# A change to a kernel

A Trainium2 kernel in raw Bass. Each change is traced through the code before it is run; then its result is given, and at the end why.

## The inputs

From the reference program:

~~~python
D_MODEL = 1024
BATCH = 1
SEQ = 256
DEPTH = 2
N_HEADS = 16
HEAD_DIM = D_MODEL // N_HEADS
N_KV_HEADS = 4
GROUP = N_HEADS // N_KV_HEADS
ROT_DIM = HEAD_DIM // 4
ROPE_THETA = 500000.0
WINDOW = 128
BLOCK = 128
CONV_WIDTH = D_MODEL
CONV_K = 3
D_FF = -(-8 * D_MODEL // (3 * 256)) * 256
Q_W = N_HEADS * HEAD_DIM
KV_W = N_KV_HEADS * HEAD_DIM
IN_COLS = Q_W + 2 * KV_W + 3 * CONV_WIDTH + 2 * D_MODEL
RMS_EPS = 1e-6
NEG_INF = -1e30
CHUNK = 64
N_A_LAYERS = DEPTH // 2
N_B_LAYERS = DEPTH - N_A_LAYERS
EPS = 1e-6
MA_HEADS = 8
MA_QK = 64
MA_V = D_MODEL // MA_HEADS
MA_CONV = 4
MA_QK_COLS = 2 * MA_HEADS * MA_QK
MA_PROJ = MA_QK_COLS + 2 * D_MODEL + 2 * MA_HEADS
SB_HEADS = 16
SB_DIM = D_MODEL // SB_HEADS
SB_BLOCK = 128
PEER_HEADS = 8
PEER_NKEYS = 128
PEER_EXPERTS = PEER_NKEYS * PEER_NKEYS
PEER_QDIM = 256
PEER_TOPK = 16
PEER_BLOCK = 128
_drawn_inputs = setup_inputs
def setup_inputs(seed=0):
    out = dict(first_inputs(seed))
    for name, value in second_inputs(seed + 1).items():
        if name != "x":
            out[name + "_2"] = value
    return out
def setup_inputs(seed=0):
    import zlib
    import numpy as np
    out = dict(_drawn_inputs(seed))
    spreads = {}
    factors = {'attn_sink': 8.0,
     'ada_b_2': 8.0,
     'norm_mix_g_2': 8.0,
     'norm_ffn_g_2': 8.0,
     'ma_hnorm_g_2': 8.0,
     'kv_ada_b_2': 8.0,
     'kv_norm_g_2': 8.0,
     'k_norm_g_2': 8.0,
     'sb_q_norm_g_2': 8.0}
    for name, (base, spread) in spreads.items():
        noise = np.random.default_rng([zlib.crc32(name.encode()), seed]).standard_normal(out[name].shape)
        drawn = base * np.exp(spread * noise) if base else spread * noise
        out[name] = __import__('jax').numpy.asarray(drawn.astype(out[name].dtype))
    for name, factor in factors.items():
        out[name] = (out[name] * factor).astype(out[name].dtype)
    return out
~~~

## The kernel

This version passes the check below. Parts that the changes do not touch are left out, as marked.

~~~python
import math
from contextlib import ExitStack
import numpy as np
import concourse.bass as bass
from concourse import mybir
F32 = mybir.dt.float32
F32R = mybir.dt.float32r
I32 = mybir.dt.int32
U32 = mybir.dt.uint32
ALU = mybir.AluOpType
ACT = mybir.ActivationFunctionType
AX = mybir.AxisListType
# ... lines 13 to 15 left out
NT = SEQ // P
# ... lines 17 to 53 left out
PEER_HEADS, NKEYS, TOPK = 8, 128, 16
# ... lines 55 to 66 left out
ROW = [EIGHTS[q] if q < len(EIGHTS) else TEN[(q - len(EIGHTS)) % PLACES] for q in range(DEPTH * NT * PICKS)]
EARLIER = [[p for p in range(max(0, q - PLACES), q) if ROW[p] == ROW[q]][-1:] for q in range(len(ROW))]
TURN = [ROW[:q + 1].count(ROW[q]) for q in range(len(ROW))]
PART = 2
LAST = DEPTH * NT * PICKS - 1
PAIRED = LAST + 1 - PART
DIAGS = 16
HALF_TILE = P // 2
SIDES_FIRST = [(0,), (1, 2), (3,), (4, 5), (6, 7)]
SIDES_LATER = [(0, 1), (2, 3), (4, 5), (6, 7)]
CHOSEN = [[e * TOPK + k for es in (SIDES_LATER if tt else SIDES_FIRST) for k in range(TOPK) for e in es] for tt in range(DEPTH * NT)]
SIDE = [c // TOPK % 2 for tile in CHOSEN for c in tile]
FIRST_OF_SIDE = [tt * PICKS + SIDE[tt * PICKS:(tt + 1) * PICKS].index(s) for tt in range(DEPTH * NT) for s in range(2)]
LAST_OF_SIDE = [(tt + 1) * PICKS - 1 - SIDE[tt * PICKS:(tt + 1) * PICKS][::-1].index(s) for tt in range(DEPTH * NT) for s in range(2)]
CORE = 4
CHOICES = [[(0, 0, 1), (0, 1, 4), (0, 4, 8)], [(0, 0, 8)], [(1, 0, 4), (1, 4, 8)], [(1, 0, 4), (1, 4, 8)]]
CHOICES_BEFORE = [0, 3, 4, 6, 8]
def counted(first, steps):
    out = []
    for name, n in steps:
        first += n
        out.append((name, first))
    return dict(out)
QUERIES_BY = ((0, 0), (0, 1), (1, 0), (0, 2), (0, 3), (1, 2), (1, 1), (1, 3))
KEYS_BEFORE = (1, 2, 4, 8)
CHOICE_WORK = (6, 6, 8, 8, 8, 8, 6, 6, 8, 8, 5, 5, 5, 5, 6, 6, 6, 6, 5, 5, 6, 6, 3, 9, 9, 9, 9, 9, 9, 2)
SECOND_BEST = 21
def choice(name, n, calls=1, quiet=0):
    whole, done, out = calls * sum(CHOICE_WORK) - quiet, -quiet, []
    for i, w in enumerate(calls * CHOICE_WORK):
        out.append(((name, i), n * max(0, done + w) // whole - n * max(0, done) // whole))
        done += w
    return out
# ... lines 100 to 109 stand in the diff
    return k if k == PICKS else max(0, (k - 1) // PART * PART)
S2 = DEPTH * SLOTS_A
N_MIX, N_FFN, N_KV, LCONV = 0, 2 * KC, 4 * KC, 5 * KC
NCOL2 = 5 * KC + LSTM_CONV * KC
PEER_A_UNITS = 8 + 8 + 8 + 2
LSTM_A_UNITS = 6 + 4 + LSTM_HEADS + 4
# ... lines 116 to 121 stand in the diff
PLAN = [counted(0, choice("part", 13, 1, sum(CHOICE_WORK) // 4) + [("between", 7)] + choice("rest", 25) + [("late", 13)] + choice("choose", 50)),
        plan_of(0), plan_of(1), counted(0, [("first", 2)] + choice("late", 40))]
assert max(max(p.values()) for p in PLAN) <= PICKS
BEGINS = [[min(p for p in range(PICKS) if h0 <= CHOSEN[tt][p] // TOPK < h1) for _, h0, h1 in CHOICES[tt]] for tt in range(DEPTH * NT)]
STICK_FULL = [DEPTH * A_UNITS + LSTM_A_UNITS + PEER_A_UNITS + TILE_A_UNITS * t + 11 for t in range(NT)]
def build(nc, ins, out):
    ctx = ExitStack()
    with ctx:
        def sem(name):
            return ctx.enter_context(nc.semaphore(name))
        def psum(name):
            return ctx.enter_context(nc.psum_tensor(name, [P, 512], F32))
        def sb(name, shape, dt=F32, stack=ctx):
            return stack.enter_context(nc.sbuf_tensor(name, shape, dt))
        def twice(name, shape, stack=ctx):
            with ExitStack() as once:
                plain = sb(name, shape, F32, once)
            return plain, sb(name + "_r", shape, F32R, stack)
        ident = sb("ident", [P, P])
        halves = sb("halves", [P, HALF_TILE])
        x = sb("x", [P, NT, D])
        normed = ExitStack()
        xn = sb("xn", [P, NT, D], F32, normed)
        normed.close()
        flo_b = sb("flo_b", [P, KC, SEQ], F32R)
        hT, hT_r = twice("hT", [P, KC, SEQ])
        wring, wring_r = twice("wring", [P, B, KC, COLS])
        adac = sb("adac", [P, ADA_CHUNKS])
        adal = sb("adal", [P, ADA_LAYER])
        cols2 = sb("cols2", [P, NCOL2])
        adab = sb("adab", [P, ADA_CHUNKS])
        rsb = sb("rsb", [P, 32])
# ... lines 154 to 245 left out
        sc = se("sc", [P, 2 * PEER_HEADS, NKEYS])
# ... lines 247 to 271 left out
        qpt = cand[:, :, :].rearrange("p h (a n) -> p (h a) n", a=2)
        def sk(name, shape, dt=F32):
            return sb(name, shape, dt)
        after = sk("after", [P, P])
# ... lines 276 to 286 left out
        ls, ex = pair_in(sc, 0), pair_in(sc, 1)
# ... lines 288 to 302 left out
        pa_full, pa_free = sem("pa_full"), sem("pa_free")
# ... lines 304 to 349 left out
        qp_ready, sc_ready, chosen = sem("qp_ready"), sem("sc_ready"), sem("chosen")
# ... lines 351 to 462 left out
        def _(pe):
# ... lines 464 to 532 left out
            def bank_a():
                u = na[0]
                na[0] += 1
                pe.wait_ge(pa_free, u + 1)
                return pa[u % 2]
            def idle_products(n):
                pe.wait_ge(pa_free, na[0] + 2)
# ... lines 540 to 544 left out
            for l in range(DEPTH):
# ... lines 546 to 569 left out
                for t in range(NT):
                    for i in (Q_S, Q_S + 1):
# ... lines 572 to 582 left out
                        m.then_inc(pa_full, 1)
                banks = [bank_a(), bank_a()]
                for n in (2 * KV_S, 2 * KV_S + 1):
                    split(n)
                    for t in range(NT):
                        m = rows_product(banks[t], n, tile_of(x_hi, t), tile_of(x_lo, t))
                        if n % 2:
                            m.then_inc(pa_full, 1)
                    half_done(n)
                for n in range(2 * CB_S, 2 * CC_S):
                    col_unit(bank_a(), n, x_hi, x_lo, pa_full)
                pe.wait_ge(rope_done, l + 1)
                for j in range(KC // 2):
# ... lines 596 to 602 left out
                    m.then_inc(pa_full, 1)
                for j in range(KV_HEADS // 2):
# ... lines 605 to 608 left out
                    m.then_inc(pa_full, 1)
# ... lines 610 to 639 left out
                for s in range(16):
# ... lines 641 to 643 left out
                    else:
                        col_unit(bank_a(), n, x_hi, x_lo, pa_full)
# ... lines 646 to 661 left out
                for j in range(KC // 2):
# ... lines 663 to 666 left out
                    m.then_inc(pa_full, 1)
# ... lines 668 to 683 left out
                def down_product(n, t):
# ... lines 685 to 687 left out
                    cut = slice(t * P, (t + 1) * P)
                    for k in range(nk):
                        for q, (f, w) in enumerate(((fhi[:, k0 + k, cut], w_hi), (fhi[:, k0 + k, cut], w_lo), (flo(k0 + k)[:, cut], w_hi))):
# ... lines 691 to 743 left out
                def first_columns():
# ... lines 745 to 749 left out
                    m.then_inc(pa_full, 1)
# ... lines 751 to 787 left out
            def gate_row_half(c0, half):
# ... lines 789 to 793 left out
                m.then_inc(pa_full, 1)
# ... lines 795 to 797 left out
            def experts_first():
# ... lines 799 to 801 left out
                def queries(t, j, after_column=lambda c: None):
# ... lines 803 to 806 left out
                    for c in range(4):
# ... lines 808 to 810 left out
                        if c == 3:
                            i.then_inc(pa_full, 1)
                            owed[0] += t
                            settle()
                        after_column(c)
                def keys(t, q4):
                    pe.wait_ge(qp_ready, QUERIES_BY.index((t, q4)) + 1)
                    key_bank(lambda hp, cut: qp[t][:, hp, cut], q4)
# ... lines 819 to 829 left out
                def divided_queries(t, j):
                    queries(t, j, lambda c: weighted(0, EARLY_COLUMNS[t, j][c], False))
# ... lines 832 to 848 left out
                keys(0, 0)
                queries(0, 1)
                rows_back(0)
                keys(0, 1)
                pe.wait_ge(thT_ready, 2)
                queries(1, 0)
                divided_queries(0, 2)
                keys(0, 2)
                divided_queries(0, 3)
                keys(0, 3)
                divided_queries(1, 2)
                divided_queries(1, 1)
                weighted(0, ROWS_BACK, False)
                rows_back(1)
                divided_queries(1, 3)
                for q4 in range(4):
                    weighted(0, EARLY_KEYS[q4], False)
                    keys(1, q4)
                for k, (_, c) in zip(EARLY_GATES, LATE_ROWS):
                    weighted(0, k, False)
                    gate_row(c * KC)
            def rows_back(t):
                for s in range(2):
                    cut = slice(t * P + s * HALF_TILE, t * P + (s + 1) * HALF_TILE)
                    for half in range(2):
                        b = bank_a()
                        for i in range(4):
                            for a in range(2):
                                m = nc.tensor.matmul(b[a * HALF_TILE:(a + 1) * HALF_TILE, i * P:(i + 1) * P], hT[:, 4 * half + i, cut], ident[:, :],
                                                     start=True, stop=True)
                        m.then_inc(pa_full, 1)
            def key_bank(q, q4):
                b = bank_a()
                for i in range(4):
                    s, half = i // 2, i % 2
                    cut = slice(s * HALF_TILE, (s + 1) * HALF_TILE)
                    for a in range(2):
# ... lines 886 to 894 stand in the diff
                    b = bank_a()
                    for m in (2 * j, 2 * j + 1):
                        if t == 0:
                            pe.wait_ge(whi_ready, DEPTH * HALVES + m + 1)
                            if m == 2:
                                norm_transposes(DEPTH, 0, 1, bank_d, pd_full)
                        arrived = (lambda k: None) if m else lambda k, t=t: k % 4 == 0 and pe.wait_ge(hT_ready, 8 * DEPTH + 2 * t + k // 4 + 1)
                        lower_there = (lambda m=m: split(m)) if t == 0 else lambda: None
                        i = rows_product_late(b, m, tile_of(x_hi, t), tile_of(x_lo, t), arrived, lower_there)
                        if t:
                            half_done(m)
                    i.then_inc(pa_full, 1)
            for m in range(4, 8):
                split(m)
                b = bank_d()
                for c in range(2):
                    i = columns_product(b, m, c, seq_of(x_hi), seq_of(x_lo))
                i.then_inc(pd_full, 1)
                half_done(m)
            pe.wait_ge(wg_ready, 1)
            for g in range(2):
                for k in range(KC):
                    for q, (w, h) in enumerate(((wg_hi, x_hi), (wg_hi, x_lo), (wg_lo, x_hi))):
                        m = mm(pr[0][0:LSTM_HEADS, g * SEQ:(g + 1) * SEQ], w[:, k, g * LSTM_HEADS:(g + 1) * LSTM_HEADS], seq_of(h)(k),
                               k == 0 and q == 0, k == KC - 1 and q == 2)
            m.then_inc(if_full, 1)
            gate_bank = []
            def gate_piece(p, part=None):
                m, t = 8 + p // 2, p % NT
                if part != 1:
                    if t == 0:
                        split(m)
# ... lines 927 to 960 left out
            def lstm_values(h):
# ... lines 962 to 966 left out
                nc.tensor.matmul(b[:, n:2 * n], Pl[:, h % 2, 2 * P:3 * P], vaug[:, 1, h, :], start=False, stop=True).then_inc(pa_full, 1)
# ... lines 968 to 980 left out
            def y_columns(t):
                for half in range(2):
# ... lines 983 to 987 left out
                    m.then_inc(pa_full, 1)
# ... lines 989 to 991 left out
            def weighted(tt, k, late=True):
                until = tt * PICKS + (multiplied(k) if late else k)
                while multiplied_rows[0] < until:
                    q = multiplied_rows[0]
                    both = q + 1 < min(until, PAIRED) and SIDE[q] != SIDE[q + 1]
                    multiplied_rows[0] += 2 if both else 1
                    if q % PICKS == 0 and tt:
                        pe.wait_ge(sums_read, tt)
                    pe.wait_ge(diag_ready, multiplied_rows[0])
                    for half in range(2):
                        for p in range(q, multiplied_rows[0]):
                            side = slice(SIDE[p] * HALF_TILE, (SIDE[p] + 1) * HALF_TILE)
                            m = nc.tensor.matmul(pr[half][side, :], diag[:, p % DIAGS, :], row(p)[:, D + half * 512:D + (half + 1) * 512],
                                                 start=p in FIRST_OF_SIDE, stop=p in LAST_OF_SIDE)
                            if half:
                                m.then_inc(rows_free, 1)
                            elif p == LAST:
                                m.then_inc(sums_full, 1)
                if k == PICKS:
                    pe.drain().then_inc(sums_full, 1)
            def weights2(m):
                pe.wait_ge(w2_in[m % R2], 16 * (m // R2 + 1))
            def used2():
                pe.drain().then_inc(w2_free, 1)
            def tile_rows(bank, full, m, src, halfway=lambda: None):
# ... lines 1017 to 1023 left out
                used2()
            def second_layer(t):
                m0, cut = t * SLOTS_T, slice(t * P, (t + 1) * P)
                tt, at = 1 + t, PLAN[1 + t]
                weighted(tt, at["norm"])
                pe.wait_ge(txn_ready, NT + 2 * t + 1)
                tile_columns(bank_d, pd_full, xn[:, t])
                weighted(tt, at["col1"])
                pe.wait_ge(thT_ready, NT + 2 * t + 1)
                for j in range(6):
                    src = hkT[:, :, :] if j < 4 else hT[:, :, cut]
                    tile_rows(bank_a, pa_full, m0 + j, lambda k: src[:, k, :])
                    weighted(tt, at["in", j])
                pe.wait_ge(sqk_ready, 2 * t + 1)
                tile_columns(bank_a, pa_full, krow)
                pe.wait_ge(sqk_ready, 2 * t + 2)
                tile_columns(bank_a, pa_full, qrow)
                weighted(tt, at["heads"])
# ... lines 1042 to 1065 left out
                    m.then_inc(cum_full, 1)
                held = []
                def stick_values(g):
                    n = g0 + g
                    if g == 0:
                        held.extend([bank_a(), bank_a()])
                    pe.wait_ge(a_exp, n + 1)
                    for i, h in enumerate(groups[g]):
                        c = slice((h % 8) * SB_DIM, (h % 8 + 1) * SB_DIM)
                        for s in range(ks):
                            a0 = (i * ks + s) * P
                            m = nc.tensor.matmul(held[h // 8][:, c], ex[:, n % 2, a0:a0 + P], vrow[:, s, h * SB_DIM:(h + 1) * SB_DIM],
                                                 start=(s == 0), stop=(s == ks - 1))
                    m.then_inc(pa_full if g in (len(groups) // 2 - 1, len(groups) - 1) else a_used, 1)
                z_scores(0)
                for i in range(len(groups) + 2):
                    if i + 1 < len(groups):
                        z_scores(i + 1)
                    if 1 <= i <= len(groups):
                        sums_after(i - 1)
                    weighted(tt, at["core", i] - CORE // 2, False)
                    if i >= 2:
                        stick_values(i - 2)
                    weighted(tt, at["core", i], False)
                pe.wait_ge(ty_rows, t + 1)
                tile_columns(bank_a, pa_full, xn[:, t])
                weighted(tt, at["o"])
                pe.wait_ge(tyT_ready, t + 1)
                for j in (6, 7):
                    tile_rows(bank_d, pd_full, m0 + j, lambda k: hT[:, k, cut],
                              lambda j=j: t and weighted(tt, at["mid"] - (2 if j == 6 else 0), False))
                weighted(tt, at["fnorm"])
                pe.wait_ge(txn_ready, NT + 2 * t + 2)
# ... lines 1099 to 1118 stand in the diff
            for t in range(NT):
                second_layer(t)
            weighted(3, PICKS)
        @block.scalar
        def _(act):
            act.sem_inc(pa_free, 2)
            def squares(e, t):
                act.wait_ge(x_ready, NT * e + t + 1)
                nc.scalar.activation(junk[:, :], x[:, t, :], ACT.Square, accum_out=ssx[:, t:t + 1])
                act.drain()
                nc.scalar.activation(rsx[:, t:t + 1], ssx[:, t:t + 1], ACT.Abs_reciprocal_sqrt, bias=EPS, scale=1.0 / D).then_inc(ss_ready, 1)
                act.drain()
            def cast_half(n):
                raw, hi = half_of(n, wring)
                nc.scalar.copy(hi, raw).then_inc(whi_ready, 1)
            act.wait_ge(c_in, 16)
            nc.scalar.activation(crow[:, :], crow[:, :], ACT.Silu).then_inc(c_ready, 1)
            na = [0]
            def take():
                u = na[0]
                na[0] += 1
                act.wait_ge(pa_full, u + 1)
                return pa[u % 2][:, :]
            def upper(l, n):
                act.wait_ge(half_used, l * HALVES + n + 1)
                i = n // 2
                if n % 2 == 0:
                    act.wait_ge(w_in_slot[i % R], landed_b(i) if l == DEPTH else l * LANDED_LAYER[i % R] + landed(i))
                cast_half(n)
            def tile_upper(l, n, t):
                for j in range(2):
                    c, cut = slice(4 * j, 4 * j + 4), slice(t * P, (t + 1) * P)
                    act.wait_ge(h_raw, 8 * l + 4 * n + 2 * t + j + 1)
                    nc.scalar.copy(hhi[:, c, cut] if n else x_hi[:, t, c, :], hT[:, c, cut]).then_inc(h_hi, 1)
            def tile_modulated(t):
# ... lines 1154 to 1160 left out
                for j in range(2):
                    c, cut = slice(4 * j, 4 * j + 4), slice(t * P, (t + 1) * P)
                    if j == 0:
                        act.wait_ge(h_raw, 8 * DEPTH + t + 1)
                    nc.scalar.copy(x_hi[:, t, c, :], hT[:, c, cut]).then_inc(h_hi, 1)
            def v_rows(j, t):
                nc.scalar.copy(vaug[:, t, 4 * j:4 * j + 4, 0:LSTM_V], take().rearrange("p (h v) -> p h v", v=LSTM_V)).then_inc(pa_free, 1)
# ... lines 1168 to 1176 left out
            for l in range(DEPTH):
# ... lines 1178 to 1190 left out
                for k, (t, c) in enumerate(((0, 0), (0, 1), (1, 0), (1, 1), (0, 2), (1, 2))):
                    if k >= 2:
                        upper(l, k + 2)
                    nc.scalar.copy(zrow[:, t, c * 512:(c + 1) * 512], take()).then_inc(pa_free, 1)
# ... lines 1195 to 1197 left out
                for j in range(4):
                    nc.scalar.copy(cbT[:, 2 * j:2 * j + 2, :].rearrange("p c n -> p (c n)"), take()).then_inc(pa_free, 1)
                    upper(l, 2 * CB_S + j + LEAD)
                for j in range(4):
                    nc.scalar.copy(qT[:, 2 * j:2 * j + 2, :].rearrange("p c n -> p (c n)"), take()).then_inc(pa_free, 1)
                for j in range(2):
                    nc.scalar.copy(kT[:, 2 * j:2 * j + 2, :].rearrange("p c n -> p (c n)"), take()).then_inc(pa_free, 1)
                act.drain()
                act.sem_inc(qk_ready, 1)
                for s in range(16):
                    j = s % 4
                    dst = {0: ccT, 2: sga, 3: sgb}.get(s // 4)
                    if dst is not None:
                        if s // 4 == 2:
                            act.wait_ge(cc_free, l * 4 + j + 1)
                        nc.scalar.copy(dst[:, 2 * j:2 * j + 2, :].rearrange("p c n -> p (c n)"), take()).then_inc(pa_free, 1)
# ... lines 1214 to 1233 left out
                for j in range(4):
                    nc.scalar.copy(o_hi[:, 2 * j:2 * j + 2, :].rearrange("p c n -> p (c n)"), take()).then_inc(o_split, 1)
# ... lines 1236 to 1249 left out
                for u in range(FC):
# ... lines 1251 to 1260 left out
                    if u == 3:
                        nc.scalar.copy(fhi[:, 0:2, :].rearrange("p c n -> p (c n)"), take()).then_inc(first_split, 1)
# ... lines 1263 to 1290 left out
            def flat(v):
                return v.rearrange("p c n -> p (c n)")
            def experts_first():
                for t in range(NT):
                    tile_squares(t, mixed, True)
                def query(t, j):
                    nc.scalar.copy(flat(qp[t][:, 4 * j:4 * j + 4, :]), take()).then_inc(pa_free, 1)
                    act.drain().then_inc(qp_ready, 1)
                def key(t, q4):
                    nc.scalar.copy(flat((sc, sc1)[t][:, 4 * q4:4 * q4 + 4, :]), take()).then_inc(pa_free, 1)
                    act.drain().then_inc(sc_ready, 1)
# ... lines 1302 to 1305 left out
                rows_back(0)
                key(0, 1)
                query(1, 0)
                gelus(0, EARLY_COLUMNS[0, 2][2])
                query(0, 2)
                gelus(0, EARLY_COLUMNS[0, 2][3])
                key(0, 2)
                gelus(0, PLAN[0]["part", SECOND_BEST])
                exponents(1, 0, *CHOICES[0][1][1:])
                gelus(0, EARLY_COLUMNS[0, 3][2])
                query(0, 3)
                gelus(0, EARLY_COLUMNS[0, 3][3])
                key(0, 3)
                gelus(0, EARLY_COLUMNS[1, 2][2])
                query(1, 2)
                gelus(0, EARLY_COLUMNS[1, 1][2])
                query(1, 1)
                gelus(0, EARLY_COLUMNS[1, 1][3])
                gelus(0, PLAN[0]["rest", SECOND_BEST])
                exponents(2, 0, *CHOICES[0][2][1:])
                gelus(0, ROWS_BACK)
                rows_back(1)
                gelus(0, EARLY_COLUMNS[1, 3][2])
                query(1, 3)
                for q4 in range(4):
                    gelus(0, EARLY_KEYS[q4])
                    key(1, q4)
                for k, (g, _) in zip(EARLY_GATES, LATE_ROWS):
                    gelus(0, k)
                    gate_rows(g)
            def gate_row_half(g, half):
                nc.scalar.copy(grows[:, g, half * 512:(half + 1) * 512], take()).then_inc(pa_free, 1)
# ... lines 1338 to 1347 left out
            def rows_back(t):
                for s in range(2):
                    for half in range(2):
                        nc.scalar.copy(hrow[:, t, s, half * 512:(half + 1) * 512], take()).then_inc(pa_free, 1)
            def exponents(n, t, h0, h1):
                act.wait_ge(g_arg, n + 1)
                nc.scalar.activation(wexp[:, t, h0:h1], wexp[:, t, h0:h1], ACT.Exp).then_inc(g_exp, 1)
# ... lines 1355 to 1364 left out
            def gelus(tt, k):
                while gated[0] < (tt * PICKS + k) // PART:
                    g = gated[0]
                    gated[0] += 1
                    p = g * PART % PICKS
                    if g * PART == PAIRED:
                        for q in range(PAIRED, LAST + 1):
                            last_gelu(q)
                        continue
                    act.wait_ge(dots_ready, g + 1)
                    nc.scalar.activation(gel[:, p:p + PART], dots[:, p:p + PART], ACT.Gelu)
                    act.drain()
                    for i in range(p, p + PART):
                        c = CHOSEN[g * PART // PICKS][i]
                        nc.scalar.activation(gel[:, i:i + 1], gel[:, i:i + 1], ACT.Copy,
                                             scale=wexp[:, g * PART // PICKS % NT, c // TOPK, c % TOPK:c % TOPK + 1])
                    act.drain()
                    for q in range(g * PART, (g + 1) * PART):
                        if q >= DIAGS:
                            act.wait_ge(rows_free, q - DIAGS + 1)
                        nc.scalar.activation(diag[:, q % DIAGS, :], halves[:, :], ACT.Copy, scale=gel[:, q % PICKS:q % PICKS + 1]).then_inc(diag_ready, 1)
# ... lines 1386 to 1397 left out
            nc.scalar.copy(wg_hi[:, :, :], wg[:, :, :]).then_inc(wg_split, 1)
# ... lines 1399 to 1420 left out
            for h in range(LSTM_HEADS + 1):
# ... lines 1422 to 1426 left out
                if h:
                    b = take()
                    nc.scalar.copy(numS[:, h - 1].rearrange("p t v -> p (t v)"), b[:, 0:2 * (LSTM_V + 1)])
# ... lines 1430 to 1432 left out
                    m.then_inc(pa_free, 1)
# ... lines 1434 to 1443 left out
            for t in range(NT):
                for half in range(2):
                    b = take()
# ... lines 1447 to 1457 left out
            gelus(0, PLAN[0]["choose", SECOND_BEST])
            exponents(CHOICES_BEFORE[1], 1, 0, 8)
            gelus(0, PICKS)
            gelus(1, PLAN[1]["first"])
            def second_layer(t):
                tile_squares(t, experts_done)
                cut = slice(t * P, (t + 1) * P)
                tt, at = 1 + t, PLAN[1 + t]
                gelus(tt, at["col1"])
                for n, dst in enumerate((krow[:, :], vrow[:, t], qrow[:, :])):
                    for j in range(2):
                        nc.scalar.copy(dst[:, j * 512:(j + 1) * 512], take()).then_inc(pa_free, 1)
                        if j:
                            act.drain().then_inc(srow_ready, 1)
                        gelus(tt, at["in", 2 * n + j])
                for dst in (skT[:, :, cut], sqT(t)):
                    for half in range(2):
                        nc.scalar.copy(dst[:, 4 * half:4 * half + 4, :], take().rearrange("p (c n) -> p c n", n=P)).then_inc(pa_free, 1)
                act.drain().then_inc(sT_ready, 1)
                gelus(tt, at["heads"])
                groups, g0 = STICK_GROUPS[t], STICK_BEFORE[t]
                def logs(i):
                    n = g0 + i
                    r = n % 2
                    act.wait_ge(z_full, n + 1)
                    nc.scalar.activation(az[:, r, :], pd[r][:, :], ACT.Abs)
                    act.drain()
                    nc.scalar.activation(az[:, r, :], az[:, r, :], ACT.Exp, scale=-1.0)
                    act.drain()
                    nc.scalar.activation(az[:, r, :], az[:, r, :], ACT.Ln, bias=1.0).then_inc(sL_ready, 1)
                nc.scalar.preload_act_table_set("natural_log_exp_and_others")
                logs(0)
                for i in range(len(groups) + 2):
                    gelus(tt, at["core", i])
                    if i <= len(groups):
                        nc.scalar.preload_act_table_set("natural_log_exp_and_others")
                    if i + 1 < len(groups):
                        logs(i + 1)
                    if 1 <= i <= len(groups):
                        n = g0 + i - 1
                        act.wait_ge(ex_ready, n + 1)
                        nc.scalar.activation(ex[:, n % 2, :], ex[:, n % 2, :], ACT.Exp).then_inc(a_exp, 1)
                for half in range(2):
                    nc.scalar.copy(xn[:, t, half * 512:(half + 1) * 512], take()).then_inc(pa_free, 1)
                act.drain().then_inc(ty_rows, 1)
                gelus(tt, at["o"])
                for half in range(2):
                    nc.scalar.copy(hT[:, 4 * half:4 * half + 4, cut], take().rearrange("p (c n) -> p c n", n=P)).then_inc(pa_free, 1)
                act.drain().then_inc(tyT_ready, 1)
# ... lines 1507 to 1523 stand in the diff
                second_layer(t)
            gelus(3, PLAN[3]["late", SECOND_BEST])
            exponents(CHOICES_BEFORE[4] - 1, 1, *CHOICES[3][-1][1:])
            gelus(3, PICKS)
        @block.gpsimd
        def _(pool):
            pool.wait_ge(w_in_slot[0], 16)
            pool.dma_start(mask8[:, :, :], ins["c_mask8"]).then_inc(const_in, 16)
            pool.dma_start(cs[:, :, :, :], ins["c_cs"]).then_inc(const_in, 16)
            pool.dma_start(adab[:, :], ins["ada_bias"]).then_inc(adab_in, 16)
            pool.wait_ge(c_ready, 1)
            with pool.Fori(0, ADA_CHUNKS // 2) as i:
                for a in range(2):
                    pool.wait_ge(ada_free, 2 * i + a + 1)
                    pool.sem_inc(wait_seen, 1)
                    pool.dma_start(aring[:, a, :], ins["ada_rows"][bass.ds(2 * i + a, 1)].rearrange("a p n -> p (a n)")).then_inc(ada_in[a], 16)
            for tt in range(DEPTH * NT):
                for p in range(PICKS):
                    q = tt * PICKS + p
                    for r in range(2):
                        if q == ROW.index(HALF_RING + 2 * r):
                            pool.wait_ge(w_free, S2 + SLOTS_B - 3 + r + R)
                    for i, begin in enumerate(BEGINS[tt]):
                        if p == begin:
                            pool.wait_ge(chosen, CHOICES_BEFORE[tt] + i + 1)
                    for p0 in EARLIER[q]:
                        pool.wait_ge(rows_free, p0 + 1)
                    pool.sem_inc(wait_seen, 1)
                    pool.indirect_dma_start(out=row(q), out_offset=None, in_=ins["peer_uv"],
                                            in_offset=bass.IndirectOffsetOnAxis(ap=eidx[:, tt % NT, CHOSEN[tt][p]:CHOSEN[tt][p] + 1], axis=0)).then_inc(row_in[ROW[q]], 16)
        @block.vector
        def _(dve):
# ... lines 1556 to 1609 left out
            def take():
                u = nd[0]
                nd[0] += 1
                dve.wait_ge(pd_full, u + 1)
                return pd[u % 2]
# ... lines 1615 to 1617 left out
            def tile_raw(l, n, t):
                cut = slice(t * P, (t + 1) * P)
                for j in range(2):
                    b = take()
                    c, g = slice(4 * j, 4 * j + 4), (G_PRE, G_FFN)[n] + 4 * j
                    gb = cols[:, g:g + 4].unsqueeze(2).to_broadcast([P, 4, P])
                    nc.vector.tensor_tensor(hT[:, c, cut], b[:, :].rearrange("p (c n) -> p c n", c=4), gb, ALU.mult).then_inc(pd_free, 1)
                    dve.drain()
                    dve.sem_inc(h_raw, 1)
            def tile_lower(l, n, t):
                cut = slice(t * P, (t + 1) * P)
                for j in range(2):
                    c = slice(4 * j, 4 * j + 4)
                    dve.wait_ge(h_hi, 8 * l + 4 * n + 2 * t + j + 1)
                    nc.vector.tensor_tensor(hlo[:, c, cut] if n else x_lo[:, c, cut], hT[:, c, cut],
                                            hhi[:, c, cut] if n else x_hi[:, t, c, :], ALU.subtract).then_inc(hT_ready, 1)
# ... lines 1634 to 1636 left out
            def lstm_raw(t):
                b = take()
# ... lines 1639 to 1647 left out
            def lstm_lower(t):
                cut = slice(t * P, (t + 1) * P)
                for j in range(2):
                    c = slice(4 * j, 4 * j + 4)
                    dve.wait_ge(h_hi, 8 * DEPTH + 2 * t + j + 1)
                    nc.vector.tensor_tensor(x_lo[:, c, cut], hT[:, c, cut], x_hi[:, t, c, :], ALU.subtract).then_inc(hT_ready, 1)
# ... lines 1654 to 1665 left out
            for l in range(DEPTH):
# ... lines 1667 to 1674 left out
                def gained(n, k):
                    t, half = ROWS_BY[n][k]
                    cut = slice(half * 512, (half + 1) * 512)
                    dve.wait_ge(row_seen, 4 * (2 * l + n) + k + 1)
                    nc.vector.tensor_tensor(gain_rows[:, t, cut], pr[2 * t + half][:, :], post_gain[:, n, cut], ALU.mult).then_inc(row_read, 1)
# ... lines 1680 to 1748 left out
                def conv_in(j):
                    b = take()
# ... lines 1751 to 1794 left out
                for j in range(4):
                    b = take()
# ... lines 1797 to 1808 left out
                for j in range(4):
# ... lines 1810 to 1812 left out
                    nc.vector.tensor_tensor(o_lo[:, v, :].rearrange("p c n -> p (c n)"), pa[u % 2][:, :],
                                            o_hi[:, v, :].rearrange("p c n -> p (c n)"), ALU.subtract).then_inc(pa_free, 1)
# ... lines 1815 to 1818 left out
                for j in range(4):
                    b = take()
# ... lines 1821 to 1855 left out
                for u in range(FC):
# ... lines 1857 to 1864 left out
                    else:
                        b = take()
# ... lines 1867 to 1876 left out
                    if u == 3:
                        dve.wait_ge(first_split, l + 1)
                        v = l * A_UNITS + A_UNITS - 1
                        nc.vector.tensor_tensor(flo_a[:, 0:2, :].rearrange("p c n -> p (c n)"), pa[v % 2][:, :],
                                                fhi[:, 0:2, :].rearrange("p c n -> p (c n)"), ALU.subtract).then_inc(pa_free, 1)
# ... lines 1882 to 1937 left out
            def gated_half(t, g, half):
                c = slice(half * 512, (half + 1) * 512)
                b = take()
# ... lines 1941 to 1958 left out
            def tile_modulated(outs, between=lambda n: None):
                for half in range(2):
                    b = take()
# ... lines 1962 to 1990 left out
            def before_conv(j):
                b = take()
# ... lines 1993 to 2042 left out
            def decay(h):
                dve.wait_ge(m_full, h + 1)
                for s_, (a0, a1, m0) in enumerate(((0, SEQ, 0), (SEQ, 3 * P, P))):
                    nc.vector.scalar_tensor_tensor(Dt[:, h % 2, a0:a1], pr[h % 2][:, m0:SEQ], gcol[:, s_, h:h + 1], biglm[:, a0:a1],
# ... lines 2047 to 2092 left out
            def y_lower(t):
                for half in range(2):
                    u = A_BANKS + 2 * t + half
                    dve.wait_ge(y_split, 2 * t + half + 1)
                    for i in range(4):
                        c, cut = 4 * half + i, slice(t * P, (t + 1) * P)
                        m = nc.vector.scalar_tensor_tensor(y_lo[:, c, cut], pa[u % 2][:, i * P:(i + 1) * P], hng[:, c:c + 1],
                                                           y_hi[:, c, cut], ALU.mult, ALU.subtract)
                    dve.drain()
                    dve.sem_inc(pa_free, 1)
# ... lines 2103 to 2117 left out
            for half in range(2):
                c = slice(half * 512, (half + 1) * 512)
                dve.wait_ge(late_rows, half + 1)
                nc.vector.tensor_tensor(xn[:, 1, c], pr[2 + half][:, :], grows[:, 0, c], ALU.mult)
            gated_sum(1, mixed)
            tile_normed(1, 1, True)
            tile_modulated([(1, hT[:, :, P:SEQ])])
            def parts(lists, n):
                k = len(lists)
                return [lists[k * i // n:k * (i + 1) // n] for i in range(n)]
            def top16(src, vals, idxs, lists, spread):
                for part in parts(lists, 2):
                    for i in part:
                        nc.vector.max(vals(i)[:, 0:8], src(i))
                    spread()
                dve.drain()
                for part in parts(lists, 4):
                    for i in part:
                        nc.vector.max_index(idxs(i)[:, 0:8], vals(i)[:, 0:8], src(i))
                        nc.vector.match_replace(src(i), vals(i)[:, 0:8], src(i), -3e38)
                    spread()
                dve.drain()
                for part in parts(lists, 2):
                    for i in part:
                        nc.vector.max(vals(i)[:, 8:16], src(i))
                    spread()
                dve.drain()
                for part in parts(lists, 2):
                    for i in part:
                        nc.vector.max_index(idxs(i)[:, 8:16], vals(i)[:, 8:16], src(i))
                    spread()
                dve.drain()
# ... lines 2150 to 2156 stand in the diff
                nc.vector.tensor_copy(topf[:, h], topi[:, h])
                shape = [P, nh, TOPK, TOPK]
                for c0, i0, i1, nj in PAIR_BLOCKS:
                    pairs = cand[:, h, c0:c0 + (i1 - i0) * nj].rearrange("p h (i j) -> p h i j", j=nj)
                    nc.vector.tensor_tensor(pairs, top[:, h, 0, i0:i1].unsqueeze(3).to_broadcast([P, nh, i1 - i0, nj]),
                                            top[:, h, 1, 0:nj].unsqueeze(2).to_broadcast([P, nh, i1 - i0, nj]), ALU.add)
                dve.drain()
                spread()
                spread()
                pick = sc[:, 2 * h0:2 * h1, :].rearrange("p (h a) n -> p h (a n)", a=2)
                top16(lambda i: cand[:, i, 0:PAIRS], lambda i: gt[:, i, :], lambda i: pos[:, i, :], range(h0, h1), spread)
                nc.vector.tensor_tensor(wexp[:, t, h], gt[:, h, :], gt[:, h, 0:1].to_broadcast([P, nh, TOPK]), ALU.subtract)
                dve.drain()
                dve.sem_inc(g_arg, 1)
                pf = pos[:, h, :].rearrange("p h k -> p (h k)")
                nc.vector.tensor_scalar(hilo[:, 0, p], pf, 4, None, ALU.logical_shift_right)
                nc.vector.tensor_scalar(hilo[:, 1, p], pf, 15, None, ALU.bitwise_and)
                nc.vector.tensor_scalar(topi[:, h, 0, :], pos[:, h, :], 2, None, ALU.logical_shift_right)
                nc.vector.tensor_scalar(topi[:, h, 1, :], pos[:, h, :], 12, None, ALU.bitwise_and)
                dve.drain()
                nc.vector.tensor_scalar(pf, pf, 6, None, ALU.logical_shift_right)
                nc.vector.tensor_copy(hilof[:, :, p], hilo[:, :, p])
                nc.vector.tensor_copy(top[:, h], topi[:, h])
                dve.drain()
                nc.vector.tensor_copy(gt[:, h, :], pos[:, h, :])
                high, low = [hilof[:, a, p].rearrange("p (h k) -> p h k", k=TOPK) for a in range(2)]
                nc.vector.scalar_tensor_tensor(high, top[:, h, 0, :], -12.0, high, ALU.add, ALU.max)
                dve.drain()
                nc.vector.tensor_tensor(top[:, h, 1, :], top[:, h, 1, :], gt[:, h, :], ALU.mult)
                dve.drain()
                nc.vector.tensor_tensor(low, low, top[:, h, 1, :], ALU.subtract)
                dve.drain()
# ... lines 2189 to 2227 left out
            def spread_over(tt, name):
                i = [0]
                def step():
                    picks(tt, PLAN[tt][name, i[0]])
                    i[0] += 1
                return step
# ... lines 2234 to 2253 left out
            choose(0, 0)
            choose(1, 0, spread_over(0, "part"))
            picks(0, PLAN[0]["between"])
            choose(2, 0, spread_over(0, "rest"))
            picks(0, PLAN[0]["late"])
            choose(3, 1, spread_over(0, "choose"))
            picks(0, PICKS)
            finish(0)
            def second_layer(t):
                tt, at = 1 + t, PLAN[1 + t]
                cut = slice(t * P, (t + 1) * P)
# ... lines 2265 to 2274 left out
                tile_norm(t, NT + 2 * t, [(4, hkT[:, :, :]), (2, hT[:, :, cut])], upto("cols", "col0", "col1"))
# ... lines 2276 to 2287 left out
                for i in range(len(groups) + 2):
                    picks(tt, at["core", i] - CORE // 2)
                    if 1 <= i <= len(groups):
# ... lines 2291 to 2294 left out
                        if g >= 2:
                            k = g - 2
                            if k == len(groups) // 2 - 1:
                                dve.wait_ge(pa_full, STICK_FULL[t])
# ... lines 2299 to 2322 left out
                tile_norm(t, NT + 2 * t + 1, [(3, hT[:, :, cut])], upto("fcols", "fcol0", "fcol1"))
                picks(tt, at["keys"])
                between = spread_over(tt, "choose")
                for i in range(len(CHOICES[2 + t]) - t):
                    choose(CHOICES_BEFORE[2 + t] + i, t, between)
# ... lines 2328 to 2331 left out
            choose(CHOICES_BEFORE[4] - 1, 1, spread_over(3, "late"))
# ... lines 2333 to 2396 left out
~~~

## The check

Each version is built for the chip and then run in the instruction-level simulator with its race detector on. The run must end, and the outputs must be finite and agree with the reference within bounds. A version can fail by a data race, a semaphore race, a deadlock, NaN or inf, wrong values, a read of memory that it has not written, or a refusal by the build. The simulator fills memory that was never written with NaN and refuses most reads of bytes that still belong to an earlier tile.

## Change 1, to the kernel above

~~~diff
--- before.py
+++ after.py
@@ -100,10 +100,10 @@
 def groups_of(t):
     return [(("core", i), CORE) for i in range(len(STICK_GROUPS[t]) + 2)]
 def plan_of(t):
-    out, q, step = ((3, 3, 41), (2, 2, 20))[t]
+    out, q, step = ((3, 3, 49), (2, 2, 23))[t]
     return counted(0, [("first", 2), ("norm", 2), ("cols", 4), ("col0", 2), ("col1", 2)] + [(("in", j), 3) for j in range(6)]
                    + [("heads", 2)] + groups_of(t) + [("o", 2), ("mid", 4 * t), ("out0", out), ("out1", out), ("fnorm", 2), ("fcols", 2), ("fcol0", 1), ("fcol1", 1)]
-                   + [(("q", j), q) for j in range(4)] + [("keys", 5)] + choice("choose", step, 2 - t))
+                   + [(("q", j), q) for j in range(2)] + [("keys", 3 - t)] + choice("choose", step, 2 - t))
 EARLY_COLUMNS = {(0, 2): (0, 0, 2, 4), (0, 3): (8, 10, 14, 16), (1, 2): (18, 20, 20, 24), (1, 1): (28, 30, 32, 34), (1, 3): (42, 44, 46, 48)}
 ROWS_BACK, EARLY_KEYS, EARLY_GATES = 40, (50, 52, 54, 56), (60, 64)
 def multiplied(k):
@@ -116,6 +116,7 @@
 TILE_A_UNITS = 10 + 2 + 2 + 4 + 4 + 4
 A_BANKS = DEPTH * A_UNITS + 4 + LSTM_HEADS + 4
 SLOTS_L, SLOTS_B, R2, SLOTS_T = 8, 12, 2, 12
+LATE_COLUMNS, LATE_ROWS_BACK = {2: (2, 4, 6, 8), 3: (10, 12, 14, 16)}, 20
 STICK_GROUPS = [[[h + p + 2 * i for i in range(4)] for h in (0, 8) for p in range(2)],
                 [[h + p + 2 * i for i in range(2)] for h in (0, 4, 8, 12) for p in range(2)]]
 STICK_BEFORE = [0, len(STICK_GROUPS[0])]
@@ -886,9 +887,6 @@
                         m = nc.tensor.matmul(b[a * HALF_TILE:(a + 1) * HALF_TILE, i * P:(i + 1) * P], q(4 * q4 + 2 * a + half, cut),
                                              keysT[:, half, :], start=True, stop=True)
                 m.then_inc(pa_full, 1)
-            def key_scores(q):
-                for q4 in range(4):
-                    key_bank(q, q4)
             idle_products(WARM["lstm input"])
             for t in range(NT):
                 for j in range(2):
@@ -1099,20 +1097,31 @@
                 tile_columns(bank_d, pd_full, xn[:, t])
                 weighted(tt, at["fcol1"])
                 pe.wait_ge(thT_ready, NT + 2 * t + 2)
-                rows_back(t)
-                for j in range(8, 12):
-                    m = m0 + j
+                def late_queries(j, after_column=lambda c: None):
+                    m = m0 + 8 + j
                     weights2(m)
                     b = bank_a()
                     for c in range(4):
                         for k in range(KC):
                             i = nc.tensor.matmul(b[:, c * P:(c + 1) * P], wring[:, m % R2, k, c * P:(c + 1) * P], hT[:, k, cut],
                                                  start=(k == 0), stop=(k == KC - 1))
-                    i.then_inc(pa_full, 1)
-                    used2()
-                    weighted(tt, at["q", j - 8])
-                pe.wait_ge(qp_ready, 4 * NT + t + 1)
-                key_scores(lambda hp, cut: qpt[:, hp, cut])
+                        if c == 3:
+                            i.then_inc(pa_full, 1)
+                            used2()
+                        after_column(c)
+                def late_keys(j):
+                    pe.wait_ge(qp_ready, 4 * (NT + t) + j + 1)
+                    key_bank(lambda hp, cut: qpt[:, hp, cut], j)
+                for j in range(2):
+                    late_queries(j)
+                    weighted(tt, at["q", j])
+                    late_keys(j)
+                weighted(tt, at["keys"])
+                for j in range(2, 4):
+                    late_queries(j, lambda c: weighted(tt, at["keys"] + LATE_COLUMNS[j][c], False))
+                    late_keys(j)
+                weighted(tt, at["keys"] + LATE_ROWS_BACK, False)
+                rows_back(t)
                 weighted(tt, PICKS)
             experts_first()
             weighted(0, PICKS)
@@ -1507,17 +1516,28 @@
                 gelus(tt, at["out1"])
                 tile_squares(t, stick_done)
                 gelus(tt, at["fcol1"])
-                rows_back(t)
-                for j in range(4):
+                def late_query(j):
                     nc.scalar.copy(flat(qpt[:, 4 * j:4 * j + 4, :]), take()).then_inc(pa_free, 1)
+                    act.drain().then_inc(qp_ready, 1)
+                def late_key(j):
+                    nc.scalar.copy(flat(sc[:, 4 * j:4 * j + 4, :]), take()).then_inc(pa_free, 1)
+                    act.drain().then_inc(sc_ready, 1)
+                for j in range(2):
+                    late_query(j)
                     gelus(tt, at["q", j])
-                act.drain().then_inc(qp_ready, 1)
-                for j in range(4):
-                    nc.scalar.copy(flat(sc[:, 4 * j:4 * j + 4, :]), take()).then_inc(pa_free, 1)
-                act.drain().then_inc(sc_ready, 1)
+                    late_key(j)
+                gelus(tt, at["keys"])
+                for j in range(2, 4):
+                    gelus(tt, at["keys"] + LATE_COLUMNS[j][2])
+                    late_query(j)
+                    gelus(tt, at["keys"] + LATE_COLUMNS[j][3])
+                    late_key(j)
                 for i, (_, h0, h1) in enumerate(CHOICES[2 + t][:2 - t]):
                     gelus(tt, at["choose", i * len(CHOICE_WORK) + SECOND_BEST])
                     exponents(CHOICES_BEFORE[2 + t] + i, t, h0, h1)
+                    if i == 0:
+                        gelus(tt, at["keys"] + LATE_ROWS_BACK)
+                        rows_back(t)
                 gelus(tt, PICKS)
                 gelus(tt + 1, PLAN[tt + 1]["first"])
             for t in range(NT):
@@ -2150,7 +2170,7 @@
             def choose(n, t, spread=lambda: None):
                 l, h0, h1 = [c for tile in CHOICES for c in tile][n]
                 own = sc1 if l == 0 and t else sc
-                dve.wait_ge(sc_ready, 4 * NT + t + 1 if l else KEYS_BEFORE[n])
+                dve.wait_ge(sc_ready, 4 * (NT + t) + h1 // 2 if l else KEYS_BEFORE[n])
                 nh, h, p = h1 - h0, slice(h0, h1), slice(h0 * TOPK, h1 * TOPK)
                 top16(lambda i: own[:, i, :], lambda i: top[:, i // 2, i % 2, :],
                       lambda i: topi[:, i // 2, i % 2, :], range(2 * h0, 2 * h1), spread)
~~~

### Trace

1. The hunks, in order.
- `plan_of`: `step` becomes 49 and 23, `("q", j)` runs over 2 entries instead of 4, and `("keys", 3 - t)` replaces 5. These are pick counts only.
- New constants `LATE_COLUMNS = {2: (2, 4, 6, 8), 3: (10, 12, 14, 16)}` and `LATE_ROWS_BACK = 20`.
- `key_scores` is removed; `key_bank` stays.
- PE tail of `second_layer`: each query bank is followed by its key bank, with `weighted(..., False)` calls between query columns; `rows_back(t)` moves to the end. It touches `pa`, `pa_full`, `qp_ready`, `diag_ready`, `qpt`, `hT`.
- ACT tail: the matching order, with `qp_ready` and `sc_ready` incremented once per quarter, and `rows_back(t)` after the first `exponents`.
- DVE `choose`: the layer-2 threshold on `sc_ready` becomes `4 * (NT + t) + h1 // 2`.

2. The plan for t=0 (tt=1), summed: first 2, norm 4, cols 8, col0 10, col1 12. Six "in" entries of 3 reach 30, and heads reaches 32. `STICK_GROUPS[0]` has 4 groups, so `groups_of(0)` has 6 entries of 4, reaching 56. Then o 58, mid 58 (4*0), out0 61, out1 64, fnorm 66, fcols 68, fcol0 69, fcol1 70, q0 73, q1 76, keys 79. `choice` sums to its n, so 79+49 = 128. PICKS is 128 (8 heads by 16), and the assertion holds. The old plan gave 70+12+5+41 = 128, which agrees with this sum.
For t=1: 32+40 = 72, o 74, mid 78, out 82, through fcol1 88, q 92, keys 94, choose 117. This is also legal. `at["keys"]` is 79, an odd number, for t=0 and 94 for t=1.

3. Does any use of `key_scores` remain? Its only printed call was `key_scores(lambda hp, cut: qpt[:, hp, cut])`, removed by the same diff. Closed as far as printed.

4. `sc_ready`: the first layer gives 8 increments (2 tiles by 4 quarters). Tile t=0 gives 9 to 12, tile t=1 gives 13 to 16. For h1=4 the wait is 8+2 = 10, and for h1=8 it is 12; at t=1 they are 14 and 16. Quarter j fills `sc[:, 4*j:4*j+4]`, which holds heads 2j and 2j+1, so heads 0 to 3 need quarters 0 and 1. The threshold fits. `qp_ready`: 8 from the first layer, then `4 * (NT + t) + j + 1` is 9 to 12 and 13 to 16, one per `late_query`. It fits.

5. `qpt` is a view of `cand`. `choose` for heads 0:4 writes `cand[:, 0:4]`, i.e. `qpt[:, 0:8]`, while queries 2 and 3 may still be written to `qpt[:, 8:16]`. Key bank j reads `q(4 * q4 + 2 * a + half, cut)`, indices 4j to 4j+3. Quarters 0 and 1 are drained into `sc` before `sc_ready` is 10, and this follows their matmuls through `pa_full`. The ranges are disjoint and the reads are ordered.

6. Bank order in `pa`: PE allocates query0, key0, query1, key1, query2, key2, query3, key3, then four `rows_back` banks. ACT takes them in that order, with `rows_back` inside `if i == 0`, which runs once for both t. There are 12 banks as before, so the parity and `STICK_FULL` are unchanged.

7. Do the `weighted` and `gelus` counts agree between columns? PE uses `late=False`, so `until = tt * PICKS + k` with no rounding. ACT uses `while gated[0] < (tt * PICKS + k) // PART`, which rounds down to pairs. With even k they agree; with odd k PE asks for one more diagonal than ACT delivers. The printed late=False arguments that passed are even: core positions 36 to 56 less 2 or not, 76 and 78 at mid, `ROWS_BACK` at 40, and the `EARLY_*` tables. Odd positions such as 73 used `multiplied(k)`, which rounds below.

8. Trace at t=0, from `weighted(tt, at["keys"])` with late true: `multiplied(79)` = 78//2*2 = 78, so `multiplied_rows` is 128+78 = 206. ACT has run `gelus(1, 79)`: (128+79)//2 = 103 groups, so `diag_ready` is 206. PE passes.
Then `late_queries(2, ...)`. Column 0: until = 128+79+2 = 209. `SIDES_LATER` alternates sides, so rows 206 and 207 go together; row 208 goes alone because 209 < 209 is false. The last wait is for `diag_ready` 209.
Column 1: until = 211, rows 209 and 210, wait for 211. Column 2: until = 213, rows 211 and 212, `pe.wait_ge(diag_ready, 213)`. This wait stands before column 3.

9. ACT meanwhile: `gelus(tt, at["keys"] + LATE_COLUMNS[j][2])` is `gelus(1, 85)`. The limit is (128+85)//2 = 106 groups, i.e. picks 0 to 211, so `diag_ready` reaches 212 and no more. Next comes `late_query(2)`, whose `take()` waits for `pa_full` of that query bank. PE increments it only at `if c == 3: i.then_inc(pa_full, 1)`, which follows the wait for 213.

10. Can anything else raise `diag_ready` to 213? The printed increment is in `gelus`, on ACT. `last_gelu`, whose body is left out, is called only for the group at `PAIRED`, far later (LAST = 511). ACT is at `take()` and its queue is FIFO, as the Trainium skill's PSUM page says, so group 106 cannot run ahead. Can the bank count be met early? `take` waits for u+1, and step 6 shows that this unit is the query bank itself. The circle is closed: PE waits for diagonal 213 from ACT, and ACT waits for the query bank from PE.

11. Could pairing make PE stop at 212? From 211, `q + 1 < min(until, PAIRED)` is 212 < 213, and sides 1 and 0 differ, so the count goes to 213. Were the pair not formed, the loop would still continue to `until` 213. No schedule avoids it.

12. The moved `rows_back`: ACT now writes `hrow[:, t]` after the `sc_ready` that formerly followed it. Its readers on DVE and the row ring's size are in left-out lines, so that order is not settled here. At t=1 the printed writes to `hT[:, :, cut]` go to the other half; where `sqT(t)`, also written there, lies is in left-out lines. On t=1, k = 94+6 = 100 is even, so that tile's columns would agree.

13. Weighing: semaphore thresholds, banks and the `qpt` overlap close. The odd 79 makes PE and ACT wait on each other in the third late query of the first second-layer tile, on every schedule. The `hrow` question would be met only later. The forecast is a deadlock.

Verdict before the run: it deadlocks (chance of passing: 3 in 100).

### Result

The version deadlocked.

~~~text
DeadlockException: Deadlock detected!
simulate(): machine quiescent with 45 timeline(s) still parked — deadlock:
  core 0 I-13689: parked on SemWait { wait: SyncWait { sync_type: semaphore, id: 116, ant_name: Some("pa_full"), wait_mode: sem_ge_imm, wait_value: Some(133), wait_reg: None }, receive_overhead_ns: 8 }
  core 0 I-16502: parked on SemWait { wait: SyncWait { sync_type: semaphore, id: 217, ant_name: Some("rows_free"), wait_mode: sem_ge_imm, wait_value: Some(212), wait_reg: None }, receive_overhead_ns: 8 }
  core 0 I-21608: parked on SemWait { wait: SyncWait { sync_type: semaphore, id: 235, ant_name: Some("row_in5"), wait_mode: sem_ge_imm, wait_value: Some(368), wait_reg: None }, receive_overhead_ns: 7 }
  core 0 I-278: parked on SemWait { wait: SyncWait { sync_type: semaphore, id: 221, ant_name: Some("w2_free"), wait_mode: sem_ge_imm, wait_value: Some(11), wait_reg: None }, receive_overhead_ns: 0 }
  core 0 I-9896: parked on SemWait { wait: SyncWait { sync_type: semaphore, id: 242, ant_name: Some("diag_ready"), wait_mode: sem_ge_imm, wait_value: Some(213), wait_reg: None }, receive_overhead_ns: 29 }
[cut]
~~~

## Trying a fix

Steps 8 to 10 found it: `diag_ready` 213 is PE's wait for odd 79+6, and `pa_full` 133 is likely ACT's `take()` for that query. The message is cut. `("keys", 3 - t)` must end even; at t=1, `SECOND_BEST` covers ACT's pick 110 with step 23 or 24.

~~~diff
--- before.py
+++ after.py
@@ -101,8 +101,8 @@
     return [(("core", i), CORE) for i in range(len(STICK_GROUPS[t]) + 2)]
 def plan_of(t):
-    out, q, step = ((3, 3, 49), (2, 2, 23))[t]
+    out, q, step = ((3, 3, 48), (2, 2, 24))[t]
     return counted(0, [("first", 2), ("norm", 2), ("cols", 4), ("col0", 2), ("col1", 2)] + [(("in", j), 3) for j in range(6)]
                    + [("heads", 2)] + groups_of(t) + [("o", 2), ("mid", 4 * t), ("out0", out), ("out1", out), ("fnorm", 2), ("fcols", 2), ("fcol0", 1), ("fcol1", 1)]
-                   + [(("q", j), q) for j in range(2)] + [("keys", 3 - t)] + choice("choose", step, 2 - t))
+                   + [(("q", j), q) for j in range(2)] + [("keys", 4 - 2 * t)] + choice("choose", step, 2 - t))
 EARLY_COLUMNS = {(0, 2): (0, 0, 2, 4), (0, 3): (8, 10, 14, 16), (1, 2): (18, 20, 20, 24), (1, 1): (28, 30, 32, 34), (1, 3): (42, 44, 46, 48)}
 ROWS_BACK, EARLY_KEYS, EARLY_GATES = 40, (50, 52, 54, 56), (60, 64)
~~~

At t=0 `keys` becomes 80 and `choose` still ends at 128; at t=1 they are 94 and 118. Every late column is then even, and both plans reach `keys` + 16 at `SECOND_BEST`, before ACT's `exponents`. Counts within PICKS hold. The remaining risk is the moved `rows_back(t)`: whether DVE's readers of `hrow` are ordered after it, at t=1 above all, rests on left-out lines. That lowers the chance. Chance of passing: 72 in 100.

The patched version passed the check.

The pass shows the circle gone; the patched version was not run on a chip. It cures the fault and keeps the interleaving. With the printed offsets `keys` must indeed be even. The sums at columns 2 and 3 and at `LATE_ROWS_BACK` must be even, because ACT runs `gelus` to the same positions before its next `take()`. Columns 0 and 1 alone could be odd: step 8's waits for 209 and 211 stop nobody, since ACT goes on to 212. Step 24 changes nothing at `SECOND_BEST` for t=1: step 23 gives 110 there too.

## Why change 1 failed

`weighted(..., False)` takes `until = tt * PICKS + k` as it stands, while `gelus` delivers whole groups of `PART = 2`. An unrounded position must therefore be even wherever ACT stops its own `gelus` at that position and its next operation depends on what the PE does after the wait. The rule comes from the code.

Before the change, the odd positions of this tail went through `multiplied(k)`, which rounds below. A chip would hang too (not run): the Trainium skill's PSUM page makes ScalarE's queue strict FIFO.

The trace in hindsight. The forecast of a deadlock was right. Steps 8 to 10 decided it, and their arithmetic holds.

Step 7 is short in one range: "core positions 36 to 56" covers only the first tile. With 8 groups the second has 10 entries, 36 to 72. They are even too, so its conclusion stands.

Steps 3 and 12 rested on left-out lines. Step 12 left the moved `rows_back` and its `hrow` readers open; the patched version keeps that order, and the simulator did not object. The same pass supports the closings on `sc_ready`, `qpt` and the banks in steps 4 to 6.

To carry over. When interleaved waits take their positions from a plan, check each new unrounded position against the producer's group size: with pairs, an odd position at which the producer stops too makes the consumer ask for one item that the producer, itself waiting on the consumer, has not made.
